# A change to a kernel

A Trainium2 kernel in Tile. Each change is traced through the code before it is run; then its result is given, and at the end why.

## The inputs

From the reference program:

~~~python
D_MODEL = 1024
BATCH = 1
SEQ = 512
DEPTH = 1
DEC_BATCH = 8
DEC_SEQ = 4
PAST_LEN = 1024
PAGE_SIZE = 128
MIX_WIDTH = D_MODEL
HEAD_DIM = 64
RWKV_WIDTH = MIX_WIDTH // 2
RWKV_HEADS = RWKV_WIDTH // HEAD_DIM
ATTN_WIDTH = MIX_WIDTH - RWKV_WIDTH
ATTN_HEADS = ATTN_WIDTH // HEAD_DIM
KV_HEADS = 2
GROUP = ATTN_HEADS // KV_HEADS
DECAY_LORA = 64
AAA_LORA = 64
GATE_LORA = 128
N_RW_COLS = 3 * RWKV_WIDTH + DECAY_LORA + AAA_LORA + GATE_LORA
N_IN_COLS = N_RW_COLS + ATTN_WIDTH + 2 * KV_HEADS * HEAD_DIM
LNX_EPS = 64e-5
WINDOW = 128
ATT_BLOCK = 128
ATTN_SCALE = HEAD_DIM ** -0.5
ROPE_THETA = 500000.0
ROT_DIM = HEAD_DIM // 4
N_META = 16
N_KEYS = 128
N_EXPERTS = N_KEYS * N_KEYS
PEER_HEADS = 8
PEER_TOPK = 16
D_KEY = 256
D_HALF = D_KEY // 2
PEER_BLOCK = 256
NORM_EPS = 1e-5
NEG_INF = -1e30
F32 = jnp.float32
kernel_name = 'hymba_rwkv7_swa_sink_peer_step'
~~~

The reference program's inputs, by name, type and shape:

~~~text
x_prompt: float32 [1, 512, 1024]
x_sample: float32 [8, 4, 1024]
cache_k_win: float32 [1, 8, 128, 2, 64]
cache_v_win: float32 [1, 8, 128, 2, 64]
state_wkv: float32 [1, 8, 8, 64, 64]
state_shift: float32 [1, 8, 1024]
meta_tokens: float32 [16, 1024]
norm1_g: float32 [1, 1024]
w_in: float32 [1, 1024, 2560]
mu_shift: float32 [1, 1792]
w0: float32 [1, 512]
w_lora_w2: float32 [1, 64, 512]
a0: float32 [1, 512]
w_lora_a2: float32 [1, 64, 512]
w_lora_g2: float32 [1, 128, 512]
k_k: float32 [1, 512]
k_a: float32 [1, 512]
r_k: float32 [1, 8, 64]
lnx_w: float32 [1, 512]
lnx_b: float32 [1, 512]
attn_sinks: float32 [1, 8]
w_out: float32 [1, 1024, 1024]
norm2_g: float32 [1, 1024]
w_query: float32 [1, 1024, 2048]
sub_keys: float32 [1, 2, 128, 128]
expert_u: float32 [1, 16384, 1024]
expert_v: float32 [1, 16384, 1024]
final_norm_g: float32 [1024]
~~~

## The kernel

This version passes the check below. Parts that the changes do not touch are left out, as marked.

~~~python
from contextlib import ExitStack
import numpy as np
import concourse.bass as bass
import concourse.tile as tile
from concourse import mybir
from concourse._compat import with_exitstack
F32 = mybir.dt.float32
I32 = mybir.dt.int32
U32 = mybir.dt.uint32
AF = mybir.ActivationFunctionType
OP = mybir.AluOpType
AX = mybir.AxisListType
PSUM = bass.MemoryType.PSUM
D = 1024
# ... lines 15 to 18 left out
HD = 64
NEG = -1e30
DECAY = float(np.exp(-0.5))
SP = 57
NT = 4
GAT = 5
NC = 568
NG = 286
# ... lines 27 to 30 left out
UV = 5
F32R = mybir.dt.float32r
def _constants():
    s = np.arange(128)[:, None]
    t = np.arange(128)[None, :]
    lev = np.stack([((t >> k) & 1 == 1) & ((s >> k) & 1 == 0) & (t >> (k + 1) == s >> (k + 1)) for k in range(6)], 1)
    ak = np.stack([-1.0 * (s < t), 1.0 * (s <= t)], 1)
# ... lines 38 to 47 stand in the diff
    k0 = np.arange(144)[None, :]
    m0 = np.where((q + 16 - k0 >= 0) & (q + 16 - k0 < W), 0.0, NEG)
    b32, s32 = np.arange(32) // 4, np.arange(32) % 4
    cb, cw = np.arange(1024) // 128, np.arange(1024) % 128
    ok = (b32[:, None] == cb[None, :]) & (cw[None, :] >= s32[:, None] + 1)
# ... lines 53 to 63 stand in the diff
    iota16 = np.tile(np.arange(16), (128, 1))
    first = np.tile([0, 16, 32, 40, 48, 52, 56, 60] + list(range(64, 72)), (128, 1))
    hb = (np.arange(128) // 64)
    rks = np.zeros((128, 4, 8))
# ... lines 68 to 80 left out
_CONST, _OFF = _constants()
_MSO = _OFF["ms"][0]
def bc(ap, shape):
    return ap.to_broadcast(shape)
@with_exitstack
def hymba_step(ctx, tc, x_prompt, x_sample, cache_k, cache_v, state_wkv, state_shift, meta, norm1_g, w_in, mu, w0,
# ... lines 87 to 89 left out
    V, A, G, T, DM = nc.vector, nc.scalar, nc.gpsimd, nc.tensor, nc.sync
    uid = [0]
    def _t(pool, tag, bufs, shape, dt=F32):
        uid[0] += 1
        return pool.tile(list(shape), dt, tag=tag, name=f"{tag}_{uid[0]}", bufs=bufs)
    dr = ctx.enter_context(tc.tile_pool(name="dr", bufs=1, space=bass.MemoryType.DRAM))
    mscr = dr.tile([20, 128, NC], F32, name="mscr")
    hscr = dr.tile([NT, 128, D], F32, name="hscr")
    xscr = dr.tile([NT, 128, D], F32, name="xscr")
    hscr_s = dr.tile([32, D], F32, name="hscr_s")
# ... lines 100 to 112 stand in the diff
    def C(name):
        o, shp = _OFF[name]
        n = int(np.prod(shp))
        a = cst[:, o:o + n]
        if len(shp) == 2:
            a = a.rearrange("p (a b) -> p a b", b=shp[1])
        elif len(shp) == 3:
            a = a.rearrange("p (a b c) -> p a b c", b=shp[1], c=shp[2])
        return a
    def transpose(out, in_):
        k = in_.shape[0]
        if in_.shape[1] == 128 and len(in_.shape) == 2:
# ... lines 125 to 151 stand in the diff
        pq = px.enter_context(tc.tile_pool(name="pq", bufs=1, space=PSUM))
        def jps(tag="ps", bufs=8):
            return _t(pq, tag, bufs, [128, 512])
# ... lines 155 to 181 left out
        def put(half, h, rows, pieces):
            p = jps().rearrange("p (a b) -> p a b", a=4)
            for j in range(4):
                k = 4 * half + j
                transpose(p[:, j, 0:rows], h[:rows, k * 128:(k + 1) * 128])
            for c0, n, view in pieces:
                for j in ([None] if n == 128 else range(4)):
                    ks = slice(4 * half, 4 * half + 4) if j is None else 4 * half + j
                    s = p[:, :, c0:c0 + n] if j is None else p[:, j, c0:c0 + n]
                    oH, oL = view(hH[:, ks]), view(hL[:, ks])
                    if j is not None and len(oH.shape) == 3:
                        s = s.rearrange("p (b s) -> p b s", s=oH.shape[2])
                    A.copy(oH, s)
                    V.tensor_tensor(oL, s, oH.bitcast(F32), OP.subtract)
# ... lines 196 to 198 left out
        for half in range(2):
# ... lines 200 to 242 left out
        rksel = cp.tile([128, 4, 8], F32, name="rksel")
# ... lines 244 to 247 left out
        g2s = cp.tile([128, 512], F32, name="g2s")
# ... lines 249 to 252 left out
        DM.dma_start(lnb, lnx_b[0].partition_broadcast(128))
        snk = cp.tile([128, 8], F32, name="snk")
        DM.dma_start(snk, sinks[0].partition_broadcast(128))
        snks = cp.tile([128, 2], F32, name="snks")
# ... lines 257 to 263 stand in the diff
            pv = jps()
            transpose(pv[:, 0:128], skr)
            A.copy(skT[:, c, :], pv[:, 0:128])
        ones = cp.tile([128, 129], F32, name="ones")
        V.memset(ones, 1.0)
        d0s = cp.tile([128, SP], F32, name="d0s")
# ... lines 270 to 277 left out
    def st(tag, bufs, shape, dt=F32):
        return _t(sb, tag, bufs, shape, dt)
    def ax(shape):
        return st("ax", 3, shape)
    def dx(shape):
        return st("dx", 3, shape)
    side, due = [], [0.0]
# ... lines 285 to 291 left out
    def pA():
        beside(RATE)
        return _t(pp, "pA", 1, [128, 512])
    def pB():
        beside(RATE)
        return _t(pp, "pB", 2, [128, 512])
# ... lines 298 to 300 left out
    def pD():
        beside(RATE)
        return _t(pp, "pD", 2, [128, 512])
    def pQ():
        beside(RATE)
        return _t(pp, "pQ", 1, [128, 512])
    def h_transposed(h, rows, put, ps):
        for half in range(2):
            p = ps().rearrange("p (a b) -> p a b", a=4)
            for j in range(4):
                k = 4 * half + j
                transpose(p[:, j, 0:rows], h[:rows, k * 128:(k + 1) * 128])
            put(half, p)
# ... lines 314 to 330 stand in the diff
            T.matmul(pw[:, b, 0:n], lora[0:64, b * 128:(b + 1) * 128], th, start=True, stop=True)
            T.matmul(pz[:, b, 0:n], lora[64:128, b * 128:(b + 1) * 128], m[64:128, 12, :], start=True, stop=True)
        sgt = st("pa", 6, [128, 4, 129])
        sg = sgt.rearrange("p a b -> p (a b)")[:, 0:4 * e].rearrange("p (a b) -> p a b", a=4)
        G.memset(sg[:, :, 0:1], 0.0)
        a = pa()
        for b in range(4):
# ... lines 338 to 349 stand in the diff
        E1 = pa(e)
        A.activation(E1, cs, AF.Exp, scale=-DECAY)
        E2 = cs
        A.activation(E2, cs, AF.Exp, scale=DECAY)
        xr, xk, xv = m[:, 0:4, :], m[:, 4:8, :], m[:, 8:12, :]
# ... lines 355 to 360 left out
        G.tensor_tensor(sq, kk, kk, OP.mult)
        pss = pA()
        T.matmul(pss[:, 0:4 * n], bones, sq.rearrange("p a b -> p (a b)"), start=True, stop=True)
        A.activation(sq.rearrange("p a b -> p (a b)"), pss[:, 0:4 * n], AF.Sqrt)
# ... lines 365 to 394 stand in the diff
        for src, dst in ((AR[:, :, 0, :], None), (bt, Bn), (kt, Kn), (xv, Vn)):
            p = pA()
            for b in range(4):
                transpose(p[:n, b * 128:(b + 1) * 128], src[:, b, :])
            if dst is None:
# ... lines 400 to 427 stand in the diff
                pb_ = pB()[:, 0:4 * n].rearrange("p (a b c) -> p a b c", a=2, b=2)
                pk_ = pB()[:, 0:4 * n].rearrange("p (a b c) -> p a b c", a=2, b=2)
                for bl in range(2):
                    blk = 2 * hg + bl
                    rhs = AR[pb:pb + 64, blk]
                    T.matmul(pb_[:n, bl].rearrange("p a n -> p (a n)"), bt[pb:pb + 64, blk, :], rhs, start=True, stop=True)
                    T.matmul(pk_[:n, bl].rearrange("p a n -> p (a n)"), kt[pb:pb + 64, blk, :], rhs, start=True, stop=True)
                if special:
# ... lines 436 to 453 stand in the diff
            return ml
        def q4():
            return pB()[:, 0:4 * n].rearrange("p (a b) -> p a b", a=4)
        for hg in range(2):
# ... lines 458 to 464 stand in the diff
                pX = q4()
                for q in range(4):
                    transpose(pX[:n, q, :], X[hg][:n, q, :])
# ... lines 468 to 470 left out
            for hg in range(2):
                pP = q4()
                for q in range(4):
                    T.matmul(pP[:n, q, :], mls[hg][:n, q, :], xs[hg][:n, q, :], start=True, stop=True)
                A.copy(xs[hg][:n], pP[:n])
            for hg in range(2):
                pQ = q4()
# ... lines 478 to 484 stand in the diff
                for q in range(4):
                    transpose(pX[:, q, :], X[hg][:, q, :])
# ... lines 487 to 489 left out
            for hg in range(2):
# ... lines 491 to 494 left out
                A.copy(xs[hg][64:128, :, 0:64], pP[64:128, 0:256].rearrange("p (a b) -> p a b", a=4))
            for hg in range(2):
                pQ = pB()
                for q in range(4):
# ... lines 499 to 507 stand in the diff
                for q in range(4):
                    pb = 64 * (q % 2)
                    T.matmul(pW[pb:pb + 64, q // 2, :], RW[:n, 1, 4 * hg + q, :], X[hg][:n, q, :], start=True, stop=True)
                A.copy(W2T[:, 2 * hg:2 * hg + 2, :], pW)
            out.update(W2T=W2T, U=sx[:, 0:512])
        for hg in range(2):
            pW = pB().rearrange("p (a b) -> p a b", a=4)
# ... lines 515 to 520 left out
        for hg in range(2):
# ... lines 522 to 543 left out
        for hg in range(2):
# ... lines 545 to 551 left out
    def gn_out(r, y, ycat):
# ... lines 553 to 556 left out
        mn = small(8, "C")[:n]
        V.tensor_scalar(mn, su, 1.0 / HD, None, OP.mult)
        V.tensor_tensor(y3, y3, bc(mn.unsqueeze(2), [n, 8, 64]), OP.subtract)
        sq = st("gn", 2, [128, 8, 64])[:n]
# ... lines 561 to 567 stand in the diff
        G.tensor_tensor(yf, yf, lnb[:n], OP.add)
        G.tensor_tensor(sq, r["Vn"][:n].rearrange("p (h d) -> p h d", h=8), bc(r["bon"][:n].unsqueeze(2), [n, 8, 64]),
# ... lines 570 to 572 left out
    def wkv_chain(r, l, ycat):
        ends = r["ends"]
        S0 = st("S0", 1, [128, 4, 64])
        V.tensor_tensor(S0, Sst, bc(ends[:, :, 1:2], [128, 4, 64]), OP.mult)
        for hb in range(2):
# ... lines 578 to 587 left out
                     start=True, stop=True)
        Y = st("gn", 2, [128, 512])
# ... lines 590 to 612 stand in the diff
            DM.dma_start(s0i.rearrange("p (h j) -> p h j", h=8), state_wkv[0, b].rearrange("h i j -> i h j"))
            p = pC()
            for blk in range(4):
                transpose(p[:, 64 * blk:64 * blk + 64], s0i[:, 128 * blk:128 * blk + 128])
            for q in range(2):
# ... lines 618 to 624 stand in the diff
        def seqsel(lhsT, pb, blk):
            p = pC()
            T.matmul(p[:n, :], lhsT, s0T[blk][pb:pb + 64, :], start=True, stop=True)
# ... lines 628 to 634 left out
        for h in range(8):
            blk, hb = h // 2, h % 2
# ... lines 637 to 639 left out
        for h in range(8):
            hc = slice(64 * h, 64 * h + 64)
# ... lines 642 to 644 left out
        for h in range(8):
            blk, hb = h // 2, h % 2
# ... lines 647 to 675 left out
    kTA = cp.tile([128, 2, 16 + 512], F32, name="kTA")
    vms = cp.tile([16, 128], F32, name="vms")
    def qkv_nat(qk, rows, ti):
        z = st("qkvn", 2, [128, 832])[:rows]
        p = pC()
        p2 = pC()
        for j in range(4):
            transpose(p[:rows, 128 * j:128 * j + 128], qk[:, j, :])
        for j in range(2):
            transpose(p2[:rows, 128 * j:128 * j + 128], qk[:, 4 + j, :])
        A.copy(z[:, 0:512], p[:rows, :])
        A.copy(z[:, 512:640], p2[:rows, 0:128])
        A.copy(z[:, 704:832], p2[:rows, 128:256])
        x = z[:, 0:640].rearrange("p (h d) -> p h d", d=64)[:, :, 0:16].rearrange("p h (a b) -> p h a b", a=2)
        rp = C("rope")
        co = bc(rp[:rows, ti, 0, :].unsqueeze(1), [rows, 10, 8])
        si = bc(rp[:rows, ti, 1, :].unsqueeze(1), [rows, 10, 8])
        uw = st("rope", 1, [128, 2, 10, 2, 8])[:rows]
        u, w = uw[:, 0], uw[:, 1]
        for a in range(2):
            G.tensor_tensor(u[:, :, a, :], x[:, :, a, :], co, OP.mult)
            G.tensor_tensor(w[:, :, a, :], x[:, :, a, :], si, OP.mult)
        G.tensor_tensor(x[:, :, 0, :], u[:, :, 0, :], w[:, :, 1, :], OP.subtract)
        G.tensor_tensor(x[:, :, 1, :], u[:, :, 1, :], w[:, :, 0, :], OP.add)
        A.copy(z[:, 640:704], z[:, 512:576])
        return z
# ... lines 702 to 721 left out
        qT = st("qT", 1, [128, 4, 128])
        A.copy(qT, pt.rearrange("p (a b) -> p a b", a=4))
        pk = pC()
# ... lines 725 to 770 left out
    def attend_sample(zs, yT):
# ... lines 772 to 776 left out
        for src, dst in ((cache_k, kw_s), (cache_v, vw_s)):
# ... lines 778 to 782 left out
        for half in range(2):
# ... lines 784 to 787 left out
        pk = pC()
# ... lines 789 to 791 left out
        pq_ = pC()
# ... lines 793 to 797 left out
        qT = st("qT", 1, [128, 128])
        A.copy(qT, pq_[:, 0:128])
        mk = dx([128, 1056])
        DM.dma_start(mk, const[:, _MSO:_MSO + 1056])
        for g in range(2):
# ... lines 803 to 826 left out
            PT = st("PT", 2, [32, 128])
# ... lines 828 to 836 left out
    def weights(w, nb):
        wt = st("wst", 2, [128, 8, 128])
        DM.dma_start(wt, w[0][:, nb * 128:(nb + 1) * 128].rearrange("(k p) c -> p k c", p=128))
        return wt
    def top16(src, vals, idx):
        V.max(vals[:, 0:8], src)
        V.max_index(idx[:, 0:8], vals[:, 0:8], src)
# ... lines 844 to 906 stand in the diff
    def halves(rows, nh, tile_):
        return (tile_("vals", [128, 2 * nh, 16])[:rows], tile_("idx", [128, 2 * nh, 16], U32)[:rows])
    def retrieve(vals, idx, rows, nh, dst, tile_):
# ... lines 910 to 914 left out
        cand = tile_("cand", [128, 576])[:rows, 0:72 * nh].rearrange("p (h n) -> p h n", n=72)
        for c0, a0_, na, nb in ((0, 0, 2, 16), (32, 2, 2, 8), (48, 4, 4, 4), (64, 8, 8, 1)):
# ... lines 917 to 919 left out
        top = tile_("top", [128, nh, 16])[:rows]
        sel = tile_("sel", [128, nh, 16], U32)[:rows]
        for h in range(nh):
            top16(cand[:, h, :], top[:, h, :], sel[:, h, :])
        def sm(dt=F32):
            return tile_("sm", [128, nh, 16], dt)[:rows]
# ... lines 926 to 938 left out
        d1 = tile_("d1", [128, nh, 16])[:rows]
        G.tensor_copy(d1[:, :, 0:1], i4[:, :, 0, 0:1])
        G.tensor_tensor(d1[:, :, 1:16], i4[:, :, 0, 1:16], i4[:, :, 0, 0:15], OP.subtract)
        res = dst[0:2] if len(dst) == 3 else [tile_("res", [128, 128])[:, 0:n] for _ in range(2)]
        for h in range(nh):
            for c, eng, tab, pos, op, val in ((0, V, first, pf, OP.is_le, d1), (1, G, iota16, bf, OP.is_equal, i4[:, :, 1, :])):
                eq = tile_("eq", [128, 16, 16])[:rows]
# ... lines 946 to 959 left out
    def experts(h2, ei, gate, nk, acc, fresh):
# ... lines 961 to 973 left out
        def dot(k, u):
            V.tensor_tensor_reduce(out=u, in0=u, in1=h2, scale=1.0, scalar=0.0, op0=OP.mult, op1=OP.add,
                                   accum_out=pre[:, k:k + 1])
# ... lines 977 to 987 left out
    def finish(x2, y, rows, dst, gf, kind="F"):
        rms(x2[:rows], y[:rows], rows, gf, kind)
        DM.dma_start(dst, y[:rows])
# ... lines 991 to 1000 stand in the diff
            G.dma_start(h2S[32 * kg:32 * kg + 32, :], hscr_s)
        box = []
        def mk():
            box.append(px2())
            return box[0]
        yield from experts(h2S, plS[0], plS[1], 32, mk, True)
        xs2 = ph2()
        G.dma_start(xs2[0:32, :], xscr_s)
        for kg in range(4):
            part = box[0]
            if kg:
                part = gat()
                G.dma_start(part[0:32, :], box[0][32 * kg:32 * kg + 32, :])
            V.tensor_tensor(xs2[0:32, :], xs2[0:32, :], part[0:32, :], OP.add)
        finish(xs2, gat(), 32, y_s.rearrange("b s d -> (b s) d"), final_g(gat()))
    def tile_experts(i, ei, ga):
        h2 = ph2()
        G.dma_start(h2, hscr[i])
        box = []
        def mk():
            x2 = px2()
            G.dma_start(x2, xscr[i])
            box.append(x2)
            return x2
        yield from experts(h2, ei, ga, 128, mk, False)
        finish(box[0], gat(), 128, y_p[0, 128 * i:128 * i + 128, :], final_g(gat()))
    def load_qk(c0, n):
        qk = st("qk6", 1, [128, 6, 128])[:, :, 0:n]
# ... lines 1029 to 1051 stand in the diff
        if i == 3:
            DM.dma_start(kw_p[0, 0].rearrange("w g d -> w (g d)"), z[:, 512:640])
            DM.dma_start(vw_p[0, 0].rearrange("w g d -> w (g d)"), z[:, 704:832])
        attend_prompt(i, z, zs.get(i - 1), ycats[i])
    def rest(i):
        yT = dx([128, 8, 128])
# ... lines 1058 to 1107 stand in the diff
    wp = st("gn", 2, [64, 512])
# ... lines 1109 to 1114 stand in the diff
    dp = ctx.enter_context(tc.tile_pool(name="dp", bufs=1, space=PSUM))
    def dt_(tag, bufs, shape, dt=F32):
        return _t(dn, tag, bufs, shape, dt)
# ... lines 1118 to 1122 left out
    for c, dst in enumerate((i1T, i2T, gaT)):
# ... lines 1124 to 1132 left out
        for half in range(2):
# ... lines 1134 to 1171 left out
        for half in range(2):
# ... lines 1173 to 1209 left out
    room = dict(vals=[(0, 0)], idx=[(0, 256)], top=[(0, 512)], sel=[(0, 640)], d1=[(0, 768)], res=[(0, 896), (0, 1024)],
                eq=[(0, 1152), (0, 1408)], sm=[(0, 1664), (0, 1792), (0, 1920), (1, 1024), (1, 1152)],
                cand=[(1, 1280)], sc=[(1, 0), (1, 512)])
    turn = {}
    def late_tile(kind, shape, dt=F32):
# ... lines 1215 to 1219 left out
    top = halves(128, 8, late_tile)
    for g in range(4):
        sc = late_tile("sc", [128, 4, 128])
# ... lines 1223 to 1252 left out
        x2, y = xy[:, 0], xy[:, 1]
        DM.dma_start(x2, xscr[2 + i])
        for half in range(2):
# ... lines 1256 to 1268 left out
def kernel(**inputs):
# ... lines 1270 to 1273 left out
    for name in _INS:
        a = np.ascontiguousarray(inputs[name])
        arrays[f"in_{name}_dram"] = a
        args.append(nc.dram_tensor(f"in_{name}_dram", a.shape, mybir.dt.from_np(a.dtype), kind="ExternalInput").ap())
    arrays["in_const_dram"] = _CONST
    args.append(nc.dram_tensor("in_const_dram", _CONST.shape, F32, kind="ExternalInput").ap())
    for i, shape in enumerate(_OUTS):
        args.append(nc.dram_tensor(f"out_{i}_dram", shape, F32, kind="ExternalOutput").ap())
# ... lines 1282 to 1285 left out
~~~

## The check

Each version is built for the chip and then run in the instruction-level simulator with its race detector on. The run must end, and the outputs must be finite and agree with the reference within bounds. A version can fail by a data race, a semaphore race, a deadlock, NaN or inf, wrong values, a read of memory that it has not written, or a refusal by the build. The simulator fills memory that was never written with NaN and refuses most reads of bytes that still belong to an earlier tile. Tile gives a tile its slot at its first write; tiles of one tag take their slots in the order in which the code first writes them, while other ready work may be reordered; a deadlock over slots is found when the kernel is built.

## Change 1, to the kernel above

~~~diff
--- before.py
+++ after.py
@@ -38,10 +38,9 @@
     seq = np.full(128, -1)
     for b in range(NB):
         seq[5 * b:5 * b + 4] = b
-    seq[40:56] = 8
     same = (seq[:, None] == seq[None, :]) & (seq[:, None] >= 0)
-    spm = np.stack([-1.0 * (same & (s < t)), 1.0 * (same & (s <= t))], 1)[:, :, :56]
-    sel = (seq[:, None] == np.arange(9)[None, :]).astype(np.float32)
+    spm = np.stack([-1.0 * (same & (s < t)), 1.0 * (same & (s <= t))], 1)[:, :, :40]
+    sel = (seq[:, None] == np.arange(8)[None, :]).astype(np.float32)
     q = np.arange(128)[:, None]
     kk = np.arange(256)[None, :]
     m1 = np.where((q + 128 - kk >= 0) & (q + 128 - kk < W), 0.0, NEG)
@@ -53,11 +52,11 @@
     nk = (b32[:, None] == b32[None, :]) & (s32[None, :] <= s32[:, None])
     ms = np.where(np.concatenate([ok, nk], 1), 0.0, NEG)
     ms = np.tile(ms, (4, 1))
-    pos = np.zeros((128, 5))
+    pos = np.zeros((128, 6))
     for i in range(4):
         pos[:, i] = NM + 128 * i + np.arange(128)
     pos[:32, 4] = 1024 + s32
-    pos[32:48, 4] = np.arange(16)
+    pos[:16, 5] = np.arange(16)
     inv = (np.float32(500000.0) ** (-np.arange(0, 16, 2, dtype=np.float32) / np.float32(16))).astype(np.float32)
     ang = pos.astype(np.float32)[:, :, None] * inv
     rope = np.stack([np.cos(ang), np.sin(ang)], 2).astype(np.float32)
@@ -100,13 +99,21 @@
     xscr_s = dr.tile([32, D], F32, name="xscr_s")
     sscr = dr.tile([32, 16, 128], F32, name="sscr")
     s1scr = dr.tile([128, 16, 128], F32, name="s1scr")
+    yscr = dr.tile([NT - 1, 128, D], F32, name="yscr")
+    yscr_s = dr.tile([128, 8, 32], F32, name="yscr_s")
     p0 = ctx.enter_context(tc.tile_pool(name="p0", bufs=1))
-    fr = ctx.enter_context(ExitStack())
+    kx = ctx.enter_context(ExitStack())
+    kp = kx.enter_context(tc.tile_pool(name="kp", bufs=1))
+    fr = kx.enter_context(ExitStack())
     cp = fr.enter_context(tc.tile_pool(name="cp", bufs=1))
     def small(n, kind, dt=F32):
         return _t(p0, "s" + kind, 4 if kind in "ABR" else 9, [128, 8], dt)[:, 0:n]
     def gat(shape=(128, D)):
         return _t(p0, "gat", GAT, shape)
+    def px2():
+        return _t(p0, "x2", 1, [128, D])
+    def ph2():
+        return _t(p0, "h2", 1, [128, D])
     ident = p0.tile([128, 128], F32, name="ident")
     DM.dma_start(ident, const[:, _OFF["ident"][0]:_OFF["ident"][0] + 128])
     cst = cp.tile([128, _MSO], F32, name="cst")
@@ -125,27 +132,18 @@
             T.transpose(out, in_, ident[:k, :k])
         else:
             T.matmul(out, in_, ident[:k, :k], start=True, stop=True)
+    epsn, epsg = (p0.tile([128, 1], F32, name=f"eps{i}") for i in range(2))
+    V.memset(epsn, 1e-5)
+    V.memset(epsg, 64e-5)
     def rsqrt(x, n, rows, mul, eps, kind):
-        v = small(n, kind)[:rows]
-        V.tensor_scalar(v, x, mul, eps, OP.mult, OP.add)
-        ti = small(n, kind, I32)[:rows]
-        V.tensor_scalar(ti, v.bitcast(I32), 1, None, OP.logical_shift_right)
-        yi = small(n, kind, I32)[:rows]
-        V.tensor_scalar(yi, ti, -1, 0x5F3759DF, OP.mult, OP.add)
-        y = yi.bitcast(F32)
-        for _ in range(3):
-            a = small(n, kind)[:rows]
-            V.tensor_tensor(a, y, y, OP.mult)
-            b = small(n, kind)[:rows]
-            V.scalar_tensor_tensor(b, a, -0.5, v, OP.mult, OP.mult)
-            y2 = small(n, kind)[:rows]
-            V.scalar_tensor_tensor(y2, b, 1.5, y, OP.add, OP.mult)
-            y = y2
+        y = small(n, kind)[:rows]
+        A.activation(y, x, AF.Sqrt, scale=mul, bias=eps[:rows])
+        V.reciprocal(y, y)
         return y
     def rms(x, out, rows, g, kind="D", junk=None):
         ss = small(1, kind)[:rows]
         A.activation(out if junk is None else junk, x, AF.Square, accum_out=ss)
-        r = rsqrt(ss, 1, rows, 1.0 / D, 1e-5, kind)
+        r = rsqrt(ss, 1, rows, 1.0 / D, epsn, kind)
         V.scalar_tensor_tensor(out, x, r, g[:rows], OP.mult, OP.mult)
     with ExitStack() as px:
         pj = px.enter_context(tc.tile_pool(name="pj", bufs=1))
@@ -257,7 +255,7 @@
         for hl in range(4):
             DM.dma_start(snks[32 * hl:32 * hl + 32, :],
                          sinks[0].rearrange("(g h) -> h g", g=2)[hl].partition_broadcast(32))
-        skT = cp.tile([128, 2, 128], F32, name="skT")
+        skT = kp.tile([128, 2, 128], F32, name="skT")
         for c in range(2):
             skr = _t(pj, "skr", 2, [128, 128])
             DM.dma_start(skr, sub_keys[0, c])
@@ -314,17 +312,19 @@
     Sst = cp.tile([128, 4, 64], F32, name="Sst")
     Sbd = cp.tile([128, 4, 2, 64], F32, name="Sbd")
     V.memset(Sbd, 0.0)
-    def rwkv_prep(c0, special):
-        n = 56 if special else 128
+    def rwkv_prep(c0, n):
+        special, meta_ = n == 40, n == 16
         e = n + 1
-        m = st("m14", 1, [128, 14, 128])[:, :, 0:n]
+        room = [gat(), gat(), gat()] if n < 128 else None
+        m = (ax([128, 14, 16]) if meta_ else st("m14", 1, [128, 14, 128]))[:, :, 0:n]
         DM.dma_start(m, mscr[0:14, :, c0:c0 + n].rearrange("k p c -> p k c"))
         def pa(n_=n):
             return st("pa", 6, [128, 4, 129])[:, :, 0:n_]
         th = st("th", 1, [64, 128])[:, 0:n]
         A.activation(th, m[0:64, 12, :], AF.Tanh)
-        gT = st("gT", 1, [128, 128])[:, 0:n]
-        A.activation(gT, m[:, 13, :], AF.Sigmoid)
+        if not meta_:
+            gT = st("gT", 1, [128, 128])[:, 0:n]
+            A.activation(gT, m[:, 13, :], AF.Sigmoid)
         pw = pA().rearrange("p (a b) -> p a b", a=4)
         pz = pA().rearrange("p (a b) -> p a b", a=4)
         for b in range(4):
@@ -338,12 +338,12 @@
             A.activation(sg[:, b, 1:e], pw[:, b, 0:n], AF.Sigmoid, bias=w0_c[:, b:b + 1])
             A.activation(a[:, b, :], pz[:, b, 0:n], AF.Sigmoid, bias=a0_c[:, b:b + 1])
         if special:
-            V.memset(sg[:, :, 5:45:5], 0.0)
+            V.memset(sg[:, :, 5:41:5], 0.0)
         cst_ = st("pa", 6, [128, 4, 129])
         cs = cst_.rearrange("p a b -> p (a b)")[:, 0:4 * e].rearrange("p (a b) -> p a b", a=4)
         for b in range(4):
-            V.tensor_tensor_scan(cs[:, b, :], d0s if special else ones, sg[:, b, :], 0.0, OP.mult, OP.add)
-        if not special:
+            V.tensor_tensor_scan(cs[:, b, :], (d0s if special else ones)[:, 0:e], sg[:, b, :], 0.0, OP.mult, OP.add)
+        if n == 128:
             mid = small(4, "A")
             V.tensor_copy(mid, cs[:, :, 64])
             V.tensor_tensor(cs, cs, bc(mid.unsqueeze(2), [128, 4, e]), OP.subtract)
@@ -365,30 +365,38 @@
         V.tensor_scalar(sq, sq, 1e-12, None, OP.max)
         V.reciprocal(sq, sq)
         V.tensor_tensor(kk, kk, sq, OP.mult)
-        bt = st("bt", 1, [128, 4, 128])[:, :, 0:n]
-        kt = st("kt", 1, [128, 4, 128])[:, :, 0:n]
+        if meta_:
+            bt, kt = (room[2][:, o:o + 64].rearrange("p (a b) -> p a b", b=n) for o in (512, 576))
+            AR = room[2][:, 640:768].rearrange("p (a c b) -> p a c b", a=4, c=2)
+        else:
+            bt = st("bt", 1, [128, 4, 128])[:, :, 0:n]
+            kt = st("kt", 1, [128, 4, 128])[:, :, 0:n]
+            if special:
+                own = px2()
+                AR = own[:, 672:992].rearrange("p (a c b) -> p a c b", a=4, c=2)
+            else:
+                AR = st("AR", 1, [128, 4, 2, 128])
         V.scalar_tensor_tensor(kt, a, -1.0, bch(ka_c), OP.add, OP.mult)
         V.scalar_tensor_tensor(kt, kt, 1.0, xk, OP.add, OP.mult)
-        rk = pa()
-        G.tensor_tensor(rk, xr, kt, OP.mult)
+        if not meta_:
+            rk = pa()
+            G.tensor_tensor(rk, xr, kt, OP.mult)
         G.tensor_tensor(bt, kk, a, OP.mult)
-        if special:
-            AR = st("h2T", 1, [128, 4, 2, 56])
-        else:
-            AR = st("AR", 1, [128, 4, 2, 128])
         V.tensor_tensor(AR[:, :, 0, :], kk, E1[:, :, 0:n], OP.mult)
         G.tensor_tensor(AR[:, :, 1, :], xr, E1[:, :, 1:e], OP.mult)
         V.tensor_tensor(bt, bt, E2[:, :, 1:e], OP.mult)
         V.tensor_tensor(kt, kt, E2[:, :, 1:e], OP.mult)
-        pbn = pA()
-        for b in range(4):
-            T.matmul(pbn[:n, 0:8], rk[:, b, :], rksel[:, b, :], start=(b == 0), stop=(b == 3))
-        bon = small(8, "B")
-        V.tensor_copy(bon[:n], pbn[:n, 0:8])
-        if special:
-            RW = dx([128, 2, 8, 64])
-            bk, vg = dx([128, 2, 512]), dx([128, 2, 512])
-            Bn, Kn, Vn, gn = bk[:, 0], bk[:, 1], vg[:, 0], vg[:, 1]
+        bon = gn = None
+        if not meta_:
+            pbn = pA()
+            for b in range(4):
+                T.matmul(pbn[:n, 0:8], rk[:, b, :], rksel[:, b, :], start=(b == 0), stop=(b == 3))
+            bon = small(8, "B")
+            V.tensor_copy(bon[:n], pbn[:n, 0:8])
+        if n < 128:
+            RW = room[0].rearrange("p (c h d) -> p c h d", c=2, h=8)
+            Bn, Kn, Vn = room[1][:, 0:512], room[1][:, 512:1024], room[2][:, 0:512]
+            gn = room[2][:, 512:1024] if special else None
         else:
             RW = st("RW", 1, [128, 2, 8, 64])
             Bn, Kn, Vn, gn = (st(x, 1, [128, 512]) for x in ("Bn", "Kn", "Vn", "g"))
@@ -400,28 +408,36 @@
                 A.mul(RW[:n, 1], p[:n].rearrange("p (h d) -> p h d", h=8), -1.0)
             else:
                 A.copy(dst[:n], p[:n])
-        p = pA()
-        T.matmul(p[:n, :], gT, g2s, start=True, stop=True)
-        A.copy(gn[:n], p[:n])
+        if not meta_:
+            p = pA()
+            T.matmul(p[:n, :], gT, g2s, start=True, stop=True)
+            A.copy(gn[:n], p[:n])
         if special:
-            ends = st("endS", 1, [128, 4, 9])
-            V.tensor_copy(ends[:, :, 0:8], E1[:, :, 4:40:5])
-            V.tensor_copy(ends[:, :, 8:9], E1[:, :, 56:57])
+            ends = st("endS", 1, [128, 4, 8])
+            V.tensor_copy(ends, E1[:, :, 4:40:5])
         else:
             ends = small(8, "A").rearrange("p (a b) -> p a b", b=2)
-            V.tensor_copy(ends[:, :, 0:1], E1[:, :, 128:129])
+            V.tensor_copy(ends[:, :, 0:1], E1[:, :, n:e])
             V.tensor_copy(ends[:, :, 1:2], E2[:, :, 0:1])
-        return dict(n=n, AR=AR, bt=bt, kt=kt, RW=RW, Bn=Bn, Kn=Kn, Vn=Vn, bon=bon, g=gn, ends=ends)
-    def wkv_local(r, special):
+        return dict(n=n, own=own if special else None, AR=AR, bt=bt, kt=kt, RW=RW, Bn=Bn, Kn=Kn, Vn=Vn, bon=bon, g=gn, ends=ends)
+    def wkv_local(r):
         n, AR, bt, kt, RW = r["n"], r["AR"], r["bt"], r["kt"], r["RW"]
         Bn, Kn, Vn = r["Bn"], r["Kn"], r["Vn"]
+        special, meta_ = n == 40, n == 16
         lev = C("lev")
-        m_ak = C("spm")[:n] if special else C("ak")
-        Yl = st("PT", 2, [128, 8, 64]) if special else st("Yl", 1, [128, 8, 64])
+        m_ak = C("spm")[:n] if special else C("ak")[:n, :, 0:n]
+        if special:
+            ys = ph2()
+            Yl = ys[:, 0:512].rearrange("p (a b) -> p a b", b=64)
+        elif not meta_:
+            Yl = st("Yl", 1, [128, 8, 64])
         LT, RB, X = [], [], []
         for hg in range(2):
             LTa = st("LT", 2, [128, 4, 128])[:, :, 0:n]
-            RBT = st("sco" if special else "RB", 2, [128, 4, 128])[:, :, 0:n]
+            if special:
+                RBT = ys[:, 512 + 160 * hg:672 + 160 * hg].rearrange("p (a b) -> p a b", b=n)
+            elif not meta_:
+                RBT = st("RB", 2, [128, 4, 128])
             for hb in range(2):
                 pb = 64 * hb
                 AK = st("AK", 1, [128, 2, 2, 128])[:, :, :, 0:n]
@@ -436,18 +452,21 @@
                     V.tensor_tensor(LTa[:n, hb:4:2, :], pb_[:n, :, 0, :], bc(m_ak[:, 0:1, :], [n, 2, n]), OP.mult)
                 else:
                     A.mul(LTa[:n, hb:4:2, :], pb_[:n, :, 0, :], -1.0)
-                V.tensor_tensor(RBT[:n, hb:4:2, :], pb_[:n, :, 1, :], bc(m_ak[:, 1:2, :], [n, 2, n]), OP.mult)
+                if not meta_:
+                    V.tensor_tensor(RBT[:n, hb:4:2, :], pb_[:n, :, 1, :], bc(m_ak[:, 1:2, :], [n, 2, n]), OP.mult)
                 V.tensor_tensor(AK[:n], pk_[:n], bc(m_ak.unsqueeze(1), [n, 2, 2, n]), OP.mult)
                 pr = pB()[:, 0:256].rearrange("p (a b c) -> p a b c", a=2, b=2)
-                for c in range(2):
+                for c in range(1 if meta_ else 2):
                     for bl in range(2):
                         h = 4 * hg + 2 * bl + hb
                         T.matmul(pr[:n, c, bl, :], AK[:n, bl, c, :], Vn[:n, 64 * h:64 * h + 64], start=True, stop=True)
                 hs = slice(4 * hg + hb, 4 * hg + hb + 3, 2)
                 A.copy(RW[:n, 0, hs, :], pr[:n, 0])
-                A.copy(Yl[:n, hs, :], pr[:n, 1])
+                if not meta_:
+                    A.copy(Yl[:n, hs, :], pr[:n, 1])
             LT.append(LTa)
-            RB.append(RBT)
+            if not meta_:
+                RB.append(RBT)
         def level(hg, k):
             ml = st("ml", 2, [128, 4, 128])[:, :, 0:n]
             G.tensor_tensor(ml[:n], LT[hg][:n], bc(lev[:n, k:k + 1, 0:n], [n, 4, n]), OP.mult)
@@ -458,7 +477,7 @@
             XT = st("XT", 2, [128, 4, 128])[:, :, 0:n]
             G.tensor_tensor(XT[:n], level(hg, 0)[:n], bc(ident[:n, 0:n].unsqueeze(1), [n, 4, n]), OP.add)
             X.append(XT)
-        for k in range(1, 6):
+        for k in range(1, 4 if meta_ else 6):
             mls = [level(hg, k) for hg in range(2)]
             xs = []
             for hg in range(2):
@@ -478,7 +497,7 @@
                 for q in range(4):
                     T.matmul(pQ[:n, q, :], xs[hg][:n, q, :], X[hg][:n, q, :], start=True, stop=True)
                 V.tensor_tensor(X[hg][:n], pQ[:n], X[hg][:n], OP.add)
-        if not special:
+        if n == 128:
             xs = []
             for hg in range(2):
                 pX = q4()
@@ -499,9 +518,16 @@
                     T.matmul(pQ[0:64, 64 * q:64 * q + 64], xs[hg][64:128, q, 0:64], X[hg][64:128, q, 64:128], start=True,
                              stop=True)
                 V.tensor_copy(X[hg][0:64, :, 64:128], pQ[0:64, 0:256].rearrange("p (a b) -> p a b", a=4))
+        if meta_:
+            for hg in range(2):
+                pW = pB()[:, 0:256].rearrange("p (a b) -> p a b", a=4)
+                for q in range(4):
+                    T.matmul(pW[:n, q, :], X[hg][:n, q, :], RW[:n, 0, 4 * hg + q, :], start=True, stop=True)
+                A.copy(RW[:n, 0, 4 * hg:4 * hg + 4, :], pW[:n])
+            return None
         out = dict(Yl=Yl, RB=RB)
         if special:
-            sx = st("wst", 2, [128, 1024])
+            sx = r["own"]
             W2T = sx[:, 512:512 + 4 * n].rearrange("p (a b) -> p a b", a=4)
             for hg in range(2):
                 pW = pB()[:, 0:2 * n].rearrange("p (a b) -> p a b", a=2)
@@ -561,7 +587,7 @@
         A.activation(sq, y3, AF.Square)
         vs = small(8, "C")[:n]
         V.tensor_reduce(vs, sq, AX.X, OP.add)
-        rs = rsqrt(vs, 8, n, 1.0 / HD, 64e-5, "C")
+        rs = rsqrt(vs, 8, n, 1.0 / HD, epsg, "C")
         V.tensor_tensor(y3, y3, bc(rs.unsqueeze(2), [n, 8, 64]), OP.mult)
         yf = y[:n]
         G.tensor_tensor(yf, yf, lnw[:n], OP.mult)
@@ -590,23 +616,19 @@
         V.tensor_tensor(Y, pY, l["Yl"].rearrange("p a b -> p (a b)"), OP.add)
         gn_out(r, Y, ycat)
     def meta_state(r):
-        n = 56
-        s8 = C("sel")[:n, 8:9]
-        mk = ax([128, 2, 512])
-        G.tensor_scalar(mk[:n, 0].rearrange("p (h d) -> p h d", h=8), r["RW"][:n, 0], s8, None, OP.mult)
-        G.tensor_scalar(mk[:n, 1], r["Vn"][:n], s8, None, OP.mult)
+        n = r["n"]
         pm = pC()
         for blk in range(4):
             for hb in range(2):
                 h = 2 * blk + hb
                 hc = slice(64 * h, 64 * h + 64)
                 o = pm[64 * hb:64 * hb + 64, 64 * blk:64 * blk + 64]
-                T.matmul(o, r["Bn"][:n, hc], mk[:n, 0, hc], start=True, stop=False)
-                T.matmul(o, r["Kn"][:n, hc], mk[:n, 1, hc], start=False, stop=True)
-        V.tensor_tensor(Sst, pm[:, 0:256].rearrange("p (a b) -> p a b", a=4), bc(r["ends"][:, :, 8:9], [128, 4, 64]),
+                T.matmul(o, r["Bn"][:n, hc], r["RW"][:n, 0, h, :], start=True, stop=False)
+                T.matmul(o, r["Kn"][:n, hc], r["Vn"][:n, hc], start=False, stop=True)
+        V.tensor_tensor(Sst, pm[:, 0:256].rearrange("p (a b) -> p a b", a=4), bc(r["ends"][:, :, 0:1], [128, 4, 64]),
                         OP.mult)
     def sample_s0():
-        s0 = [ax([128, 2, 512]) for _ in range(2)]
+        s0 = [gat((128, 2, 512)) for _ in range(2)]
         s0T = [s0[b // 2][:, b % 2, :] for b in range(4)]
         for b in range(NB):
             s0i = st("gn", 2, [64, 512])
@@ -618,7 +640,7 @@
                 A.copy(s0[q][:, :, 64 * b:64 * b + 64], p[:, 128 * q:128 * q + 128].rearrange("p (a i) -> p a i", a=2))
         return s0T
     def sample_state(r, l, s0T):
-        n = 56
+        n = r["n"]
         Bn, Kn, Vn, RW, AR, ends = r["Bn"], r["Kn"], r["Vn"], r["RW"], r["AR"], r["ends"]
         Yl, RB = l["Yl"], l["RB"]
         sel = C("sel")
@@ -844,63 +866,42 @@
         V.match_replace(src, vals[:, 0:8], src, -3.0e38)
         V.max(vals[:, 8:16], src)
         V.max_index(idx[:, 8:16], vals[:, 8:16], src)
-    def mix_and_retrieve(items):
-        x2s = []
-        for yT, rows, src, xs, hs, dst in items:
-            x2 = (dx if rows == 128 else ax)([128, D])
-            DM.dma_start(x2[:rows], src)
-            x2s.append(x2)
+    def mix_and_retrieve(yT, i, places):
+        x2 = dx([128, D])
+        DM.dma_start(x2, x_prompt[0, 128 * i:128 * i + 128, :])
         for nb in range(8):
             wt = weights(w_out, nb)
-            for (yT, rows, *_), x2 in zip(items, x2s):
-                p = pD()
-                for k in range(8):
-                    T.matmul(p[:rows, 0:128], yT[:, k, :], wt[:, k, :], start=(k == 0), stop=(k == 7))
-                o = x2[:rows, nb * 128:(nb + 1) * 128]
-                V.tensor_tensor(o, o, p[:rows, 0:128], OP.add)
+            p = pD()
+            for k in range(8):
+                T.matmul(p[:, 0:128], yT[:, k, :], wt[:, k, :], start=(k == 0), stop=(k == 7))
+            o = x2[:, nb * 128:(nb + 1) * 128]
+            V.tensor_tensor(o, o, p[:, 0:128], OP.add)
         g2v = dx([128, D])
         DM.dma_start(g2v, norm2_g[0].partition_broadcast(128))
-        junk = items[-1][0].rearrange("p a b -> p (a b)")
-        tot = sum(it[1] for it in items)
-        h2T = st("h2T", 1, [128, 8, 160])[:, :, 0:tot]
-        offs = []
-        c0 = 0
-        for (yT, rows, src, xs, hs, dst), x2 in zip(items, x2s):
-            DM.dma_start(xs, x2[:rows])
-            rms(x2[:rows], x2[:rows], rows, g2v, "E", junk[:rows])
-            DM.dma_start(hs, x2[:rows])
-            def put(half, p, c0=c0, rows=rows):
-                A.copy(h2T[:, 4 * half:4 * half + 4, c0:c0 + rows], p[:, :, 0:rows])
-            h_transposed(x2, rows, put, pD)
-            offs.append(c0)
-            c0 += rows
-        per = 4 // len(items)
-        top = None
-        for g in range(16 // per):
-            pq_ = pQ().rearrange("p (i j n) -> p i j n", i=len(items), j=per)
-            for j in range(per):
-                hc = per * g + j
+        DM.dma_start(xscr[i], x2)
+        rms(x2, x2, 128, g2v, "E", yT.rearrange("p a b -> p (a b)"))
+        DM.dma_start(hscr[i], x2)
+        h2T = st("h2T", 1, [128, 8, 128])
+        def put(half, p):
+            A.copy(h2T[:, 4 * half:4 * half + 4, :], p)
+        h_transposed(x2, 128, put, pD)
+        top = halves(128, 8, front_tile)
+        for g in range(4):
+            pq_ = pQ().rearrange("p (j n) -> p j n", j=4)
+            for j in range(4):
+                hc = 4 * g + j
                 wt = weights(w_query, hc)
                 p = pD()
                 for k in range(8):
-                    T.matmul(p[:, 0:tot], wt[:, k, :], h2T[:, k, :], start=(k == 0), stop=(k == 7))
-                qT = st("qq", 2, [128, 160])[:, 0:tot]
-                A.copy(qT, p[:, 0:tot])
-                for x, (it, o) in enumerate(zip(items, offs)):
-                    rows = it[1]
-                    T.matmul(pq_[:rows, x, j, :], qT[:, o:o + rows], skT[:, hc % 2, :], start=True, stop=True)
-            for x, it in enumerate(items):
-                rows, dst = it[1], it[5]
-                sc = st("sco", 2, [128, 576])[:rows, 0:128 * per].rearrange("p (j n) -> p j n", n=128)
-                A.copy(sc, pq_[:rows, x])
-                if isinstance(dst, bass.AP):
-                    DM.dma_start(dst[:, per * g:per * g + per, :], sc)
-                    continue
-                top = top or halves(rows, 8, front_tile)
-                for j in range(per):
-                    top16(sc[:, j, :], top[0][:, per * g + j, :], top[1][:, per * g + j, :])
-        if top:
-            retrieve(*top, 128, 8, items[0][5], front_tile)
+                    T.matmul(p[:, 0:128], wt[:, k, :], h2T[:, k, :], start=(k == 0), stop=(k == 7))
+                qT = st("qq", 2, [128, 128])
+                A.copy(qT, p[:, 0:128])
+                T.matmul(pq_[:, j, :], qT, skT[:, hc % 2, :], start=True, stop=True)
+            sc = st("sco", 2, [128, 576])[:, 0:512].rearrange("p (j n) -> p j n", n=128)
+            A.copy(sc, pq_)
+            for j in range(4):
+                top16(sc[:, j, :], top[0][:, 4 * g + j, :], top[1][:, 4 * g + j, :])
+        retrieve(*top, 128, 8, places, front_tile)
     def front_tile(kind, shape, dt=F32):
         return st(*dict(vals=("vals", 1), idx=("idxu", 1), top=("top", 1), sel=("sel", 1), sm=("hl", 4), cand=("sco", 2),
                         eq=("ce", 2), res=("res", 2), d1=("d1", 1))[kind], shape, dt)
@@ -991,10 +992,6 @@
     def final_g(t):
         G.dma_start(t, fin_g.partition_broadcast(128))
         return t
-    def px2():
-        return _t(p0, "x2", 1, [128, D])
-    def ph2():
-        return _t(p0, "h2", 1, [128, D])
     def sample_experts():
         h2S = ph2()
         for kg in range(4):
@@ -1029,23 +1026,22 @@
         DM.dma_start(qk, mscr[14:20, :, c0:c0 + n].rearrange("k p c -> p k c"))
         return qk
     def sample_qk():
-        t = load_qk(0, 56)
-        qk = st("PT", 2, [128, 6, 48])
+        t = load_qk(0, 40)
+        qk = st("PT", 2, [128, 6, 32])
         for j in range(6):
-            A.copy(qk[:, j, 0:32].rearrange("p (b s) -> p b s", s=4),
-                   t[:, j, 0:40].rearrange("p (b f) -> p b f", f=5)[:, :, 0:4])
-        A.copy(qk[:, :, 32:48], t[:, :, 40:56])
+            A.copy(qk[:, j, :].rearrange("p (b s) -> p b s", s=4),
+                   t[:, j, :].rearrange("p (b f) -> p b f", f=5)[:, :, 0:4])
         return qk
     def place(c):
         return _t(p0, "ei" + c, 1, [128, 128], I32), _t(p0, "ga" + c, 1, [128, 128])
     plS, pl0, pl1 = place("s"), place("0"), place("1")
     dsel = [[_t(p0, f"dsel{i}{c}", 1, [128, 128]) for c in range(3)] for i in range(2)]
-    dests = [pl0, s1scr, dsel[0], dsel[1]]
     ycats, zs = {}, {}
     def recur(i):
-        r = rwkv_prep(SP - 1 + 128 * i, False)
-        l = wkv_local(r, False)
-        ycats[i] = ax([128, D])
+        r = rwkv_prep(SP - 1 + 128 * i, 128)
+        l = wkv_local(r)
+        if i not in ycats:
+            ycats[i] = ax([128, D])
         wkv_chain(r, l, ycats[i])
     def attend(i):
         z = zs[i] = qkv_nat(load_qk(SP - 1 + 128 * i, 128), 128, i)
@@ -1058,50 +1054,42 @@
         def put(half, p):
             A.copy(yT[:, 4 * half:4 * half + 4, :], p)
         h_transposed(ycats[i], 128, put, pC)
-        it = [(yT, 128, x_prompt[0, 128 * i:128 * i + 128, :], xscr[i], hscr[i], dests[i])]
-        if i == 1:
-            it.insert(0, (yTs, 32, x_sample.rearrange("b s d -> (b s) d"), xscr_s, hscr_s, sscr))
-        mix_and_retrieve(it)
-    s0T = sample_s0()
-    r = rwkv_prep(0, True)
-    l = wkv_local(r, True)
+        mix_and_retrieve(yT, i, pl0)
+    r = rwkv_prep(40, 16)
+    wkv_local(r)
     meta_state(r)
-    zS = qkv_nat(sample_qk(), 48, 4)
-    DM.dma_start(vms, zS[32:48, 704:832])
+    zM = qkv_nat(load_qk(40, 16), 16, 5)
+    DM.dma_start(vms, zM[:, 704:832])
     pk = pC()
     for v_ in range(2):
-        transpose(pk[:, 64 * v_:64 * v_ + 48], zS[:, 512 + 64 * v_:640 + 64 * v_])
-    A.copy(kTA[:, :, 0:16], pk[:, 0:128].rearrange("p (a b) -> p a b", a=2)[:, :, 32:48])
+        transpose(pk[:, 64 * v_:64 * v_ + 16], zM[:, 512 + 64 * v_:640 + 64 * v_])
+    A.copy(kTA[:, :, 0:16], pk[:, 0:128].rearrange("p (a b) -> p a b", a=2)[:, :, 0:16])
+    ycats[0] = ax([128, D])
     recur(0)
+    attend(0)
+    rest(0)
+    s0T = sample_s0()
+    r = rwkv_prep(0, 40)
+    l = wkv_local(r)
     ycS = sample_state(r, l, s0T)
     yTs = st("yTs", 1, [128, 8, 32])
     p = pC().rearrange("p (a b) -> p a b", a=4)
     for j in range(4):
-        transpose(p[:, j, 0:56], ycS[0:56, 128 * j:128 * j + 128])
+        transpose(p[:, j, 0:40], ycS[0:40, 128 * j:128 * j + 128])
     for j in range(4):
         A.copy(yTs[:, j, :].rearrange("p (b s) -> p b s", s=4),
                p[:, j, 0:40].rearrange("p (b f) -> p b f", f=5)[:, :, 0:4])
-    attend(0)
+    side.append(tile_experts(0, *pl0))
+    zS = qkv_nat(sample_qk(), 32, 4)
     recur(1)
-    rest(0)
-    side.append(tile_experts(0, *pl0))
     attend_sample(zS, yTs)
+    DM.dma_start(yscr_s, yTs)
     attend(1)
-    recur(2)
-    rest(1)
-    sc = st("sco", 2, [128, 576])[:, 0:512].rearrange("p (j n) -> p j n", n=128)
-    for kg in range(4):
-        DM.dma_start(sc[32 * kg:32 * kg + 32], sscr[:, 4 * kg:4 * kg + 4, :])
-    top = halves(128, 2, front_tile)
-    for j in range(4):
-        top16(sc[:, j, :], top[0][:, j, :], top[1][:, j, :])
-    retrieve(*top, 128, 2, plS, front_tile)
-    side.append(sample_experts())
-    attend(2)
-    recur(3)
-    rest(2)
-    attend(3)
-    rest(3)
+    DM.dma_start(yscr[0], ycats[1])
+    for i in (2, 3):
+        recur(i)
+        attend(i)
+        DM.dma_start(yscr[i - 1], ycats[i])
     pz = pC()
     for blk in range(4):
         transpose(pz[0:64, 128 * blk:128 * blk + 128], Sst[:, blk, :])
@@ -1109,6 +1097,92 @@
     A.copy(wp, pz[0:64, :])
     DM.dma_start(wkv_p[0, 0].rearrange("h i j -> i h j"), wp.rearrange("p (h j) -> p h j", h=8))
     fr.close()
+    with ExitStack() as rx:
+        rq = rx.enter_context(tc.tile_pool(name="rq", bufs=1))
+        rp = rx.enter_context(tc.tile_pool(name="rp", bufs=1, space=PSUM))
+        def rt(tag, bufs, shape, dt=F32):
+            return _t(rq, tag, bufs, shape, dt)
+        def rw():
+            return _t(rp, "w", 4, [128, 512])
+        items = [(x_prompt[0, 128 * i:128 * i + 128, :], 128, xscr[i], hscr[i]) for i in (1, 2, 3)]
+        items.insert(0, (x_sample.rearrange("b s d -> (b s) d"), 32, xscr_s, hscr_s))
+        wo = []
+        for half in range(2):
+            wt = rt("wo", 2, [128, 8, 512])
+            DM.dma_start(wt, w_out[0][:, 512 * half:512 * half + 512].rearrange("(k p) c -> p k c", p=128))
+            wo.append(wt)
+        g2v = rt("g2v", 1, [128, D])
+        DM.dma_start(g2v, norm2_g[0].partition_broadcast(128))
+        h2T = rt("h2T", 1, [128, 8, 416])
+        offs = (0, 32, 160, 288)
+        ss = rt("ss", 1, [128, 4])
+        V.memset(ss, 1.0)
+        x2s = []
+        for t, (src, rows, xs, hs) in enumerate(items):
+            x2 = rt("x2", 4, [128, D])[:rows]
+            DM.dma_start(x2, src)
+            yT = rt("yT", 2, [128, 8, rows])
+            if t == 0:
+                DM.dma_start(yT, yscr_s)
+            else:
+                yc = rt("yc", 2, [128, D])
+                DM.dma_start(yc, yscr[t - 1])
+                def put(half, p, yT=yT):
+                    A.copy(yT[:, 4 * half:4 * half + 4, :], p)
+                h_transposed(yc, 128, put, rw)
+            for half in range(2):
+                p = rw()
+                for k in range(8):
+                    T.matmul(p[:rows], yT[:, k, :], wo[half][:, k, :], start=(k == 0), stop=(k == 7))
+                o = x2[:, 512 * half:512 * half + 512]
+                V.tensor_tensor(o, o, p[:rows], OP.add)
+            DM.dma_start(xs, x2)
+            A.activation(rt("junk", 1, [128, D])[:rows], x2, AF.Square, accum_out=ss[:rows, t:t + 1])
+            x2s.append(x2)
+        r = rsqrt(ss, 4, 128, 1.0 / D, epsn, "E")
+        for t, ((src, rows, xs, hs), x2, c0) in enumerate(zip(items, x2s, offs)):
+            V.scalar_tensor_tensor(x2, x2, r[:rows, t:t + 1], g2v[:rows], OP.mult, OP.mult)
+            DM.dma_start(hs, x2)
+            def put(half, p, c0=c0, rows=rows):
+                A.copy(h2T[:, 4 * half:4 * half + 4, c0:c0 + rows], p[:, :, 0:rows])
+            h_transposed(x2, rows, put, rw)
+        def rq_tile(kind, shape, dt=F32):
+            return rt(kind, dict(vals=2, idx=2, top=2, sel=2, sm=4, cand=2, eq=2, d1=2)[kind], shape, dt)
+        def rq_tile_s(kind, shape, dt=F32):
+            return rt(kind + "s", dict(sm=4, eq=2, res=2).get(kind, 1), shape, dt)
+        tops = [None, None] + [halves(128, 8, rq_tile) for _ in range(2)]
+        for g in range(4):
+            ps = [_t(rp, f"s{t}", 1, [128, 512]).rearrange("p (j n) -> p j n", j=4) for t in range(4)]
+            for j in range(4):
+                hc = 4 * g + j
+                wt = rt("wq", 6, [128, 8, 128])
+                DM.dma_start(wt, w_query[0][:, hc * 128:hc * 128 + 128].rearrange("(k p) c -> p k c", p=128))
+                p = rw()
+                for k in range(8):
+                    T.matmul(p[:, 0:416], wt[:, k, :], h2T[:, k, :], start=(k == 0), stop=(k == 7))
+                qT = rt("qq", 2, [128, 416])
+                A.copy(qT, p[:, 0:416])
+                for (_, rows, *_), c0, p in zip(items, offs, ps):
+                    T.matmul(p[:rows, j, :], qT[:, c0:c0 + rows], skT[:, hc % 2, :], start=True, stop=True)
+            for t, ((_, rows, *_), p) in enumerate(zip(items, ps)):
+                sc = rt("sco", 6, [128, 4, 128])[:rows]
+                A.copy(sc, p[:rows])
+                if t < 2:
+                    DM.dma_start((sscr, s1scr)[t][:, 4 * g:4 * g + 4, :], sc)
+                    continue
+                for j in range(4):
+                    top16(sc[:, j, :], tops[t][0][:, 4 * g + j, :], tops[t][1][:, 4 * g + j, :])
+        sc = rt("sco", 6, [128, 4, 128])
+        for kg in range(4):
+            DM.dma_start(sc[32 * kg:32 * kg + 32], sscr[:, 4 * kg:4 * kg + 4, :])
+        top = halves(128, 2, rq_tile_s)
+        for j in range(4):
+            top16(sc[:, j, :], top[0][:, j, :], top[1][:, j, :])
+        retrieve(*top, 128, 2, plS, rq_tile_s)
+        side.append(sample_experts())
+        for t in (2, 3):
+            retrieve(*tops[t], 128, 8, dsel[t - 2], rq_tile)
+    kx.close()
     ND = 256
     NJ = 64
     dn = ctx.enter_context(tc.tile_pool(name="dn", bufs=1))
~~~

### Trace

1. The diff, in its order.
- Constants: `seq` loses group 8, `spm` goes to 40 columns, `sel` to 8, `pos`/`rope` gains row 5.
- Pools: new DRAM `yscr`, `yscr_s`; `kx`, `kp`, with `fr` nested; `px2`/`ph2` defined early.
- `rsqrt` becomes ScalarE `Sqrt` plus `V.reciprocal`, with `epsn`, `epsg`. `skT` moves to `kp`.
- `rwkv_prep(c0, n)` for n = 128, 40, 16; small cases use `gat`, `px2`, `ax`.
- `wkv_local(r)`: `ph2` holds `Yl` and `RBT`; a meta exit is added.
- `meta_state`, `sample_s0`, `sample_state` sizes.
- `mix_and_retrieve` handles one tile; tiles 1 to 3 and the sample move to an `rq`/`rp` section after `fr.close()`.
- The main order and `sample_qk` change.

2. Constants. Sample tokens occupy 5b..5b+3 for b = 0..7, so columns 0..39. `spm[:n]` with n = 40 gives [40,2,40], matching `bc(m_ak[:, 0:1, :], [n, 2, n])`. Rope for meta is `rp[:16, 5]`, and `pos[:16, 5]` holds 0..15. The sample keeps index 4, rows 0..31. The constant row changes by -32 (`spm`), -1 (`sel`), +16 (`rope`), so it shrinks. `_MSO` is taken from `_OFF`.

3. `rsqrt`. `A.activation(y, x, AF.Sqrt, scale=mul, bias=eps[:rows])` computes sqrt(mul*x+eps), the same argument as before; the reciprocal follows. Is Sqrt too coarse? The Trainium skill's ScalarE page states a loose 65536 ULP budget but measured 58 ULP on [1,2), and advises VectorE's reciprocal followed by Sqrt for Rsqrt. The order here is Sqrt and then VectorE's reciprocal, mathematically equal, and the argument is at least 1e-5, so no division by zero. The bias is a written [rows,1] SBUF operand (`V.memset(epsn, 1e-5)`). Both eps tiles carry distinct names, `eps0` and `eps1`. If the builder took the tag from something other than the name, they could share one slot; the neighbouring untagged tiles also rely on `name=`. The printed lines do not settle this fully, and it stays a small risk.

4. Meta prep, n = 16, c0 = 40. Columns 40..55 of `mscr` hold the 16 meta tokens that were positions 40:56. `m` is 14*16 = 224 elements in an `ax` slot. `room[2]` divides into `Vn` 0:512, `bt` 512:576, `kt` 576:640 and `AR` 640:768 (4*2*16 = 128): disjoint. `e` = 17. The scan takes `ones[:, 0:17]` and `sg[:, b, :]` of 17. With no midpoint subtraction, `cs` starts at 0. `E1[:, :, n:e]` is index 16, the full decay, and `meta_state` reads `ends[:, :, 0:1]`, the same entry the old code took at `E1[:, :, 56:57]`. `bon` and `gn` are None and nothing in the meta path reads them.

5. Meta local. Are levels 0..3 enough? Level k joins halves of blocks of 2^(k+1); k = 3 covers 16. `range(1, 4)` after level 0 gives exactly those. `LTa` is `-pb_` unmasked, but `lev` masks each level. `Yl` and `RBT` are unset names here; every use shown stands under `if not meta_`, and the early `return None` precedes `out = dict(Yl=Yl, RB=RB)`. The solve writes `RW[:n, 0, 4*hg:4*hg+4, :]` from `pW[:n]`, [16,4,64] on both sides. RW part 0 was filled by `A.copy(RW[:n, 0, hs, :], pr[:n, 0])` with `range(1)`; only `pr[:n, 0]` is read. `meta_state` then accumulates B'U + K'V with start and stop pairs back to back in each region, so a later `start` does not cut an open group.

6. Sample prep, n = 40. `sg[:, :, 5:41:5]` gives 5,10,..,40, the same eight positions as `5:45:5`. `d0s` has 57 columns and 41 are taken. `own`: U 0:512, `W2T` 512:672 (4*40 = 160), `AR` 672:992 (320). `ys`: `Yl` 0:512, `RBT` 512:672 and 672:832. No overlap. `ends` copies `E1[:, :, 4:40:5]`, eight values into [128,4,8].

7. Slots of `gat`, GAT = 5. Meta takes 3 and their last reader is `meta_state`. `sample_s0` takes 2, then the sample prep takes 3: exactly 5. Does anything else ask for a `gat` while all five are held? `side.append(tile_experts(0, *pl0))` comes after `sample_state`, so no side work runs in between. `x2` and `h2` have one slot each; `own` and `ys` die in `sample_state`, before the expert generator takes them. No cycle.

8. `qkvn`, 2 slots. zM in 0, z0 in 1, zS in 0 after the `vms` DMA and the `kTA` copy, z1 in 0 after `attend_sample(zS, yTs)`, which stands before `attend(1)`. z0 is needed by `attend(1)` as `zs.get(0)` and keeps slot 1. z2 takes slot 1, z3 slot 0. It closes.

9. `ax`, 3 slots: `m`, then `ycats[0]`, freed by `rest(0)`; later one `ycats[i]` at a time, freed by the DMA to `yscr[i - 1]`. Pressure falls against the old order. In `rest(0)`, `dx` holds yT, x2 and g2v: three live in three slots.

10. Meta keys. `transpose(pk[:, 64*v_:64*v_+16], zM[...])` takes [16,128] into 16 columns. The copy reads only `[:, :, 0:16]`, so unwritten PSUM columns are not read. `vms` gets 16 rows.

11. `sample_qk`: `t[:, j, :]` is 40 columns, viewed as 8 by 5, and 4 are kept: 32 columns. `attend_sample` now gets 32 rows; its lines are partly left out, as are those of `sample_state`. Both served 32 and 40 useful rows before.

12. New section, lifetimes. `skT` is in `kp`, closed only at `kx.close()`. `retrieve` uses `first` and `iota16` after `cp` is gone; their definitions are left out, while a `late_tile` retrieval machinery also stands after `fr.close()`. `ident`, `epsn`, `dsel` and `plS` live in `p0`.
PSUM: `w` 4 banks plus s0..s3, exactly 8. The dense pool `dp` also opens only after `fr.close()`, and now after `rx` exits.

13. New section, data. Items: sample, tiles 1, 2, 3; offsets 0, 32, 160, 288 and 288+128 = 416 columns, under 512. `yscr[t-1]` for t = 1, 2, 3 reads 0, 1, 2, written from `ycats[1..3]`. `yscr_s` is written after `attend_sample` fills the rest of `yTs`. `ss` rows 32..127 of column 0 are 1.0 by the memset, so the [128,4] Sqrt reads no unwritten byte. The name `p` is rebound by `zip(items, offs, ps)`, but only after `A.copy(qT, p[:, 0:416])`. Four j writes with `start=True` share a bank; the skill's PSUM page says only bits are cleared, not data, and none of these accumulates later.

14. Tags there. `x2` has 4 for 4 items held to the end. Two `halves` are live in `vals`/`idx` with 2 slots. The sample retrieval uses separate `s` tags, with `res` present. `rq_tile` has no `res`, but `dsel[...]` has length 3, so `dst[0:2]` is taken. `sm` with 4 and `cand`, `eq`, `d1` match or exceed the front counts. `sco` has 6, each freed by a DMA or by `top16`.

15. Space in `rq`, KiB: wo 32, wq 24, x2 16, h2T 13, sco 12, yT 8, yc 8, g2v 4, junk 4, qq 3.3, retrieval about 22: near 147. The visible `p0` is about 38 (gat 20, x2 and h2 8, the rest small), and `skT` adds 1. That is near 186 against about 208 usable; hidden `p0` tiles could add, but the gap is 20 or so. The front shrinks: `h2T` loses 1 KiB, and `qq` shrinks too.

16. Weighing. No ordering, slot or index fault appears on the printed lines. The riskiest new access is the packed use of `own`, `ys` and `room`, closed by the disjoint ranges of steps 4 and 6 and by `side.append` after `sample_state`. What remains open lies in left-out lines and in the tagging of the two eps tiles. The forecast is that the version passes.

Verdict before the run: it passes the check (chance of passing: 80 in 100).

### Result

The version passed the check.

## Why change 1 passed

A near version deadlocked:

~~~text
DeadlockException: Deadlock detected!
Tile vals_1463_6871 (needed by I-6873, InstMax from kernel.py::864) is waiting for a slot of tag 'vals' of pool 'rq' (bufs=2); all of that tag's slots are held by vals_1378_6374, vals_1380_6376.
If the tiles on a line above must be live at the same time, raise bufs= for their tag or give some of them another tag.
  line 1354, in kernel: with tile.TileContext(nc) as tc:
~~~

From that version to this one:

~~~diff
--- before.py
+++ after.py
@@ -1149,4 +1149,6 @@
         def rq_tile(kind, shape, dt=F32):
             return rt(kind, dict(vals=2, idx=2, top=2, sel=2, sm=4, cand=2, eq=2, d1=2)[kind], shape, dt)
+        def rq_tile_s(kind, shape, dt=F32):
+            return rt(kind + "s", dict(sm=4, eq=2, res=2).get(kind, 1), shape, dt)
         tops = [None, None] + [halves(128, 8, rq_tile) for _ in range(2)]
         for g in range(4):
@@ -1174,8 +1176,8 @@
         for kg in range(4):
             DM.dma_start(sc[32 * kg:32 * kg + 32], sscr[:, 4 * kg:4 * kg + 4, :])
-        top = halves(128, 2, rq_tile)
+        top = halves(128, 2, rq_tile_s)
         for j in range(4):
             top16(sc[:, j, :], top[0][:, j, :], top[1][:, j, :])
-        retrieve(*top, 128, 2, plS, lambda kind, *a: rt("res", 2, *a) if kind == "res" else rq_tile(kind, *a))
+        retrieve(*top, 128, 2, plS, rq_tile_s)
         side.append(sample_experts())
         for t in (2, 3):
~~~

The place where this could most easily have broken is the last part of the `rq` section. `tops = [None, None] + [halves(128, 8, rq_tile) for _ in range(2)]` makes two `vals` tiles and two `idx` tiles, each tag with 2 slots. They are first written by `top16` in the `g` loop and are needed until `retrieve(*tops[t], 128, 8, dsel[t - 2], rq_tile)` at the end. Between those points the sample makes its own pair.

`top = halves(128, 2, rq_tile_s)` keeps this right. `rt(kind + "s", ...)` gives the sample pair the tags `valss` and `idxs`, so no third tile asks for `vals`.

The near version used `halves(128, 2, rq_tile)`. Its message shows a `vals` tile needed by an `InstMax`, the `V.max` of `top16`, with both slots held by `vals_1378_6374` and `vals_1380_6376`, the two tiles of `tops`. The check states that tiles of one tag are first written in code order. The sample's `retrieve` also shared `cand`, `top` and `sel` with the later ones there, so those could likely not run first and free `vals`. The build found this cycle, so that version gives no program. This version's simulator pass says nothing about a run on the chip.

The trace in hindsight. The forecast was right. Step 14 decided it: "Two `halves` are live in `vals`/`idx` with 2 slots. The sample retrieval uses separate `s` tags." It did not work out what a shared tag would do. Step 16 called the packed views the riskiest access, while the near run shows these tags were a live risk. The sums recount: 8 PSUM banks, 416 columns, and about 146.5 KiB for `rq` against "near 147". Step 14 did not check the sample's single `cands` slot; the pass covers it. The pass settles for the build and simulator the tag doubt of step 3, the left-out constants of step 12 and the hidden `p0` space of step 15. Steps 7, 9 and 11 also rested partly on left-out lines.

To carry over. When a tile helper is reused between the first write and the last read of tiles already made through it, count the live tiles per tag against `bufs`, with the new call in code order. Do this for the scratch tags inside the shared routine too.
